# A change to a kernel

A Trainium2 kernel in Tile. Each change is traced through the code before it is run; then its result is given, and at the end why.

## The inputs

From the reference program:

~~~python
D_MODEL = 2048
BATCH = 1
SEQ = 256
DEPTH = 1
CONV_WIDTH = D_MODEL // 2
CONV_K = 3
HEAD_DIM = 128
ATTN_WIDTH = D_MODEL // 2
N_HEADS = ATTN_WIDTH // HEAD_DIM
D_FF = 4 * D_MODEL
BLOCK_Q = 128
EPS = 1e-6
SPLIT_SIZES = (CONV_WIDTH, CONV_WIDTH, CONV_WIDTH,
               ATTN_WIDTH, ATTN_WIDTH, ATTN_WIDTH,
               N_HEADS, D_MODEL, D_MODEL)
IN_COLS = sum(SPLIT_SIZES)
SPLIT_POINTS = tuple(int(v) for v in np.cumsum(SPLIT_SIZES)[:-1])
ATTN_WIDTH_2 = D_MODEL // 2
ATTN_HEAD_DIM = 128
N_ATTN_HEADS = ATTN_WIDTH_2 // ATTN_HEAD_DIM
SSM_WIDTH = D_MODEL - ATTN_WIDTH_2
SSM_HEAD_DIM = 64
N_SSM_HEADS = SSM_WIDTH // SSM_HEAD_DIM
N_SSM_GROUPS = 2
SSM_HEADS_PER_GROUP = N_SSM_HEADS // N_SSM_GROUPS
D_STATE = 128
SSM_CONV = 4
SSM_CHUNK = 256
SSM_CONV_CH = SSM_WIDTH + 2 * N_SSM_GROUPS * D_STATE
MOBA_BLOCK = 256
MOBA_TOPK = 3
MOBA_Q_CHUNK = 32
REL_BUCKETS = 32
REL_MAX_DIST = 128
FFN_DIM = 5632
FFN_CONV = 3
_drawn_inputs = setup_inputs
def setup_inputs(seed=0):
    out = dict(first_inputs(seed))
    for name, value in second_inputs(seed + 1).items():
        if name != "x":
            out[name + "_2"] = value
    return out
def setup_inputs(seed=0):
    import zlib
    import numpy as np
    out = dict(_drawn_inputs(seed))
    spreads = {}
    factors = {'g_mix': 2.786,
     'b_gate': 8.0,
     'g_mlp': 3.231,
     'g_final': 2.797,
     'b_ada_2': 3.964,
     'norm_mix_g_2': 3.108,
     'rel_bias_2': 3.818,
     'attn_norm_g_2': 5.19,
     'conv_ssm_b_2': 32.357,
     'd_skip_2': 196.433,
     'ssm_norm_g_2': 5.956,
     'norm_ffn_g_2': 3.938,
     'conv_ffn_b_2': 21.662}
    for name, (base, spread) in spreads.items():
        noise = np.random.default_rng([zlib.crc32(name.encode()), seed]).standard_normal(out[name].shape)
        drawn = base * np.exp(spread * noise) if base else spread * noise
        out[name] = __import__('jax').numpy.asarray(drawn.astype(out[name].dtype))
    for name, factor in factors.items():
        out[name] = (out[name] * factor).astype(out[name].dtype)
    return out
~~~

## The kernel

This version passes the check below. Parts that the changes do not touch are left out, as marked.

~~~python
from contextlib import ExitStack
import concourse.bass as bass
import concourse.tile as tile
from concourse import mybir
from concourse._compat import with_exitstack
F32 = mybir.dt.float32
FR = mybir.dt.float32r
AF = mybir.ActivationFunctionType
OP = mybir.AluOpType
AX = mybir.AxisListType
P = 128
S = 256
D = 2048
KT = D // P
EPS = 1e-6
# ... lines 16 to 18 left out
N_UP = 22
VEC = {}
_o = 0
for _n, _w in (("g_mix", 16), ("b_gate", 32), ("conv_w", 24), ("g_mlp", 16), ("b_ada", 96),
# ... lines 23 to 27 left out
NVEC = _o
@with_exitstack
def body(ctx: ExitStack, tc: tile.TileContext, x_d, vec_d, con_d, rel_d, relc_d, gfin_d, c_d, fg_d,
         wf_d, wdt_d, win_d, wco_d, wao_d, wmix_d, wff1_d, wff2_d, wada_d, win2_d, wout_d, wup_d,
         wdn_d, rscr, xscr, out):
    nc = tc.nc
    V, A, T, G = nc.vector, nc.scalar, nc.tensor, nc.gpsimd
    cp = ctx.enter_context(tc.tile_pool(name="cp", bufs=1))
    wp = ctx.enter_context(tc.tile_pool(name="wp", bufs=3))
    sb = ctx.enter_context(tc.tile_pool(name="sb", bufs=1))
    tp = ctx.enter_context(tc.tile_pool(name="tp", bufs=2))
    acc = ctx.enter_context(tc.tile_pool(name="acc", bufs=2, space=bass.MemoryType.PSUM))
    smp = ctx.enter_context(tc.tile_pool(name="smp", bufs=4, space=bass.MemoryType.PSUM))
    def bank(name):
        return smp.tile([P, 512], F32, tag="sm", name=name)
    def q4(shape, name, dt=F32):
        return sb.tile(shape, dt, tag="q4", bufs=6, name=name)
    def a8(name, dt=FR):
        return sb.tile([P, 8, S], dt, tag="a8", bufs=2, name=name)
    def r8(name, shape=(P, D)):
        return sb.tile(list(shape), F32, tag="r8", bufs=2, name=name)
    def act_tiles(name):
        hs = [sb.tile([P, 4, S], FR, tag="actH", bufs=4, name=f"{name}H{i}") for i in range(4)]
        ls = [sb.tile([P, 4, S], FR, tag="actL", bufs=4, name=f"{name}L{i}") for i in range(4)]
        return [(hs[i][:, k, :], ls[i][:, k, :]) for i in range(4) for k in range(4)]
    def act_chunk(name, i):
# ... lines 54 to 69 stand in the diff
    ones = con[:, 256:384]
    slow = con[:, 512:640]
    cmask = con[:, 640:1024]
# ... lines 73 to 79 stand in the diff
    mod = cp.tile([P, 96], F32, name="mod")
    def ada():
        i = n_ada[0]
        n_ada[0] += 1
        w = wp.tile([P, D], F32, tag="wraw", name=f"wada{i}")
# ... lines 85 to 154 stand in the diff
        G.tensor_tensor(dst, dst, mhalf[:, :w], op=OP.pow)
    def bcast_tok(r, name, square_too=False):
# ... lines 157 to 163 stand in the diff
        o = r8(name)
        for b in range(4):
            ps = bank(f"{name}p{b}")
            for k in range(4):
                i = 4 * b + k
                T.transpose(ps[:, k * P:(k + 1) * P], cols[:, i:i + 1].to_broadcast([P, P]), ident)
            A.activation(o[:, b * 512:(b + 1) * 512], ps, AF.Copy)
        return o
    def two(bc):
        return bc[:, None, :].to_broadcast([P, 2, S])
# ... lines 174 to 180 stand in the diff
    def t_chunk(src, i, gname, acts):
        h, l = act_chunk(gname, i)
        for b in range(2):
            ps = bank(f"tr{gname}{i}{b}")
            for k in range(2):
                kt = 4 * i + 2 * b + k
                for t in range(2):
                    T.transpose(ps[:, k * S + t * P:k * S + (t + 1) * P],
                                src[:, t, kt * P:(kt + 1) * P], ident)
            for k in range(2):
                kk = 2 * b + k
                kt = 4 * i + kk
                A.activation(h[:, kk, :], ps[:, k * S:(k + 1) * S], AF.Copy, scale=vc(gname, kt))
                V.scalar_tensor_tensor(l[:, kk, :], ps[:, k * S:(k + 1) * S], vc(gname, kt),
                                       h[:, kk, :].bitcast(F32), op0=OP.mult, op1=OP.subtract)
        acts.extend((h[:, k, :], l[:, k, :]) for k in range(4))
# ... lines 197 to 215 stand in the diff
                    tt = tp.tile([P, S], F32, tag="t1k", bufs=6, name="nt")
                    A.activation(h[:, kk, :], ps[:, k * S:(k + 1) * S], AF.Identity,
                                 bias=bv[:, kt:kt + 1], scale=av[:, kt:kt + 1])
                    V.tensor_scalar(tt, ps[:, k * S:(k + 1) * S], av[:, kt:kt + 1],
                                    bv[:, kt:kt + 1], op0=OP.mult, op1=OP.add)
                    V.tensor_tensor(l[:, kk, :], tt, h[:, kk, :].bitcast(F32), op=OP.subtract)
            acts.extend((h[:, k, :], l[:, k, :]) for k in range(4))
        return acts
    def log1p_exp_neg_abs(xt, n, name):
        e = cp.tile([P, n], F32, name=name + "e")
        V.scalar_tensor_tensor(e, xt, -1.0, xt, op0=OP.mult, op1=OP.max)
        A.activation(e, e, AF.Exp, scale=-1.0)
        s = cp.tile([P, n], F32, name=name + "s")
        V.tensor_scalar(s, e, 2.0, None, op0=OP.add)
        V.reciprocal(s, s)
        V.tensor_tensor(s, s, e, op=OP.mult)
        z = cp.tile([P, n], F32, name=name + "z")
        V.tensor_tensor(z, s, s, op=OP.mult)
        p = cp.tile([P, n], F32, name=name + "p")
        V.tensor_scalar(p, z, 1.0 / 17.0, None, op0=OP.mult)
        for d in (15, 13, 11, 9, 7, 5, 3):
            V.scalar_tensor_tensor(p, p, 1.0 / d, z, op0=OP.add, op1=OP.mult)
        V.tensor_scalar(s, s, 2.0, None, op0=OP.mult)
        V.scalar_tensor_tensor(p, p, 1.0, s, op0=OP.add, op1=OP.mult)
        return p
    def head(h, qT, kT, vt, hl, bias):
        sp = bank(f"s{h}")
        q, k = qT[:, hl, :], kT[:, hl, :]
        mm(sp[:, 0:P], q[:, 0:P], k[:, 0:P], True, bias is not None)
        mm(sp[:, P:3 * P], q[:, P:S], k, False, bias is not None)
        s = tp.tile([P, 384], F32, tag="t15", bufs=4, name="s_sb")
        if bias is None:
            sel = ident[0:8, h:h + 1].to_broadcast([8, P])
            mm(sp[:, 0:P], sel, negc[0:8, 0:P], False, True)
            mm(sp[:, P:3 * P], sel, negc[0:8, :], False, True)
            V.scalar_tensor_tensor(s[:, 0:P], sp[:, 0:P], cum[:, h:h + 1], cmask[:, 0:P],
                                   op0=OP.add, op1=OP.add)
            V.scalar_tensor_tensor(s[:, P:3 * P], sp[:, P:3 * P], cum[:, 8 + h:9 + h],
                                   cmask[:, P:3 * P], op0=OP.add, op1=OP.add)
        else:
            V.tensor_tensor(s[:, 0:P], sp[:, 0:P], bias[:, h, P:S], op=OP.add)
            V.tensor_tensor(s[:, P:3 * P], sp[:, P:3 * P], bias[:, h, :], op=OP.add)
        st = tp.tile([P, 6], F32, tag="st", bufs=4, name="st")
        for i, sl in enumerate((slice(0, P), slice(P, 3 * P))):
            V.tensor_reduce(st[:, i:i + 1], s[:, sl], axis=AX.X, op=OP.max, negate=True)
            A.activation(s[:, sl], s[:, sl], AF.Exp, bias=st[:, i:i + 1],
                         accum_out=st[:, 2 + i:3 + i])
        V.reciprocal(st[:, 4:6], st[:, 2:4])
        for i, sl in enumerate((slice(0, P), slice(P, 3 * P))):
            V.tensor_scalar(s[:, sl], s[:, sl], st[:, 4 + i:5 + i], None, op0=OP.mult)
        pp = bank(f"pt{h}")
        for i in range(3):
            T.transpose(pp[:, i * P:(i + 1) * P], s[:, i * P:(i + 1) * P], ident)
        pT = tp.tile([P, 384], F32, tag="t15", bufs=4, name="pT")
        A.activation(pT, pp[:, 0:384], AF.Copy)
        o = bank(f"o{h}")
# ... lines 272 to 278 stand in the diff
            ss_chunk(x_t[:, t, n * 512:(n + 1) * 512], ss0, t, n)
# ... lines 280 to 291 stand in the diff
    for t in range(2):
        V.scalar_tensor_tensor(fx[:, 8 * t:8 * t + 8], fps[:, 8 * t:8 * t + 8], rs0[:, t:t + 1], bf,
                               op0=OP.mult, op1=OP.add)
    flp = log1p_exp_neg_abs(fx, 16, "f")
    V.scalar_tensor_tensor(flp, fx, 0.0, flp, op0=OP.min, op1=OP.subtract)
    cps = bank("cps")
    mm(cps[:, 0:8], utri, flp[:, 0:8], True, True)
    mm(cps[:, 8:16], utri, flp[:, 8:16], False, False)
    mm(cps[:, 8:16], ones, flp[:, 0:8], False, True)
    cum = cp.tile([P, 16], F32, name="cum")
    A.activation(cum, cps[:, 0:16], AF.Copy)
    ncp = bank("ncp")
    for t in range(2):
# ... lines 305 to 352 stand in the diff
        ps = bblock(win_d, 6 + j, h1, f"q{j}")
        qT = q4([P, 4, S], f"qT{j}")
        for b in range(2):
            V.scalar_tensor_tensor(qT[:, 2 * b:2 * b + 2, :], pv(ps, b), SCALE, two(rbc),
                                   op0=OP.mult, op1=OP.mult)
        ps = bblock(win_d, 8 + j, h1, f"k{j}")
        kT = q4([P, 4, S], f"kT{j}")
        for b in range(2):
            V.tensor_tensor(kT[:, 2 * b:2 * b + 2, :], pv(ps, b), two(rbc), op=OP.mult)
# ... lines 362 to 368 stand in the diff
            A.activation(ath[:, h, :], o, AF.Copy)
            V.tensor_tensor(atl[:, h, :], o, ath[:, h, :].bitcast(F32), op=OP.subtract)
    at = [(ath[:, k, :], atl[:, k, :]) for k in range(8)]
    mg = []
    mgt = []
    gas = {}
    def attn_out(j):
        ps = bblock(wao_d, j, at, f"ao{j}")
        g = gas.pop(j)
        for b in range(2):
            sl = slice(4 * j + 2 * b, 4 * j + 2 * b + 2)
            gb = g[:, 2 * b:2 * b + 2, :]
            V.tensor_tensor(gb, pv(ps, b), gb, op=OP.mult)
            V.tensor_tensor(merged[:, sl, :], merged[:, sl, :], gb, op=OP.add)
    gas[0] = gate(16, 16, "ga0")
    gas[1] = gate(17, 20, "ga1")
    attn_out(0)
    gas[2] = gate(18, 24, "ga2")
    attn_out(1)
    gas[3] = gate(19, 28, "ga3")
    attn_out(2)
    attn_out(3)
    for j in range(4):
        h, l = act_chunk("mg", j)
        for b in range(2):
# ... lines 394 to 400 stand in the diff
    for n in range(4):
        cs = slice(n * 512, (n + 1) * 512)
        xr = q4([P, 2, 512], f"xr{n}")
# ... lines 404 to 410 stand in the diff
    V.tensor_reduce(rs1, ss1, axis=AX.X, op=OP.add)
    pow_rstd(rs1, rs1, 1.0 / D)
    rbm = bcast_tok(rs1, "rbm")
    gf_bc = r8("gf_bc")
    A.dma_start(gf_bc, gfin_d.partition_broadcast(P))
    ssa = cp.tile([P, 2, 4], F32, name="ssa")
    ssb = cp.tile([P, 2, 4], F32, name="ssb")
    xsv = xscr.rearrange("(t p) d -> p t d", p=P)
    def ff1(j):
        ps = bblock(wff1_d, j, h2, f"ff1_{j}")
        uh = q4([P, 4, S], f"uh{j}", FR)
# ... lines 422 to 428 stand in the diff
        return [(uh[:, k, :], ul[:, k, :]) for k in range(4)]
    def ff2(c, u, last):
        for n in range(4):
# ... lines 432 to 438 stand in the diff
                    ss_chunk(x1[:, t, cs], ssb, t, n)
            if last:
                A.dma_start(xsv[:, :, cs], x1[:, :, cs])
    us = {0: ff1(0), 1: ff1(1), 2: ff1(2)}
    for c in range(N_FF // 2):
        ff2(c, us.pop(2 * c) + us.pop(2 * c + 1), c == N_FF // 2 - 1)
        for j in (2 * c + 3, 2 * c + 4):
            if j < N_FF:
                us[j] = ff1(j)
    while n_ada[0] < 96:
        ada()
    V.tensor_tensor(mod, mod, vec[:, VEC["b_ada"]:VEC["b_ada"] + 96], op=OP.add)
    am = cp.tile([P, 16], F32, name="am")
    V.scalar_tensor_tensor(am, mod[:, 16:32], 1.0, vec[:, VEC["norm_mix_g"]:VEC["norm_mix_g"] + 16],
                           op0=OP.add, op1=OP.mult)
    af = cp.tile([P, 16], F32, name="af")
    V.scalar_tensor_tensor(af, mod[:, 64:80], 1.0, vec[:, VEC["norm_ffn_g"]:VEC["norm_ffn_g"] + 16],
                           op0=OP.add, op1=OP.mult)
    ra = cp.tile([P, 2], F32, name="ra")
# ... lines 458 to 468 stand in the diff
    relc = q4([32, 768], "relc")
    A.dma_start(relc, relc_d)
    rps = bank("rps")
    mm(rps[0:8, 0:384], rel, relc[:, 0:384], True, True)
    rsb = q4([8, 384], "rsb")
    V.tensor_tensor(rsb, rps[0:8, 0:384], relc[0:8, 384:768], op=OP.add)
    A.dma_start(rscr, rsb)
    toep = r8("toep", (P, 8, S))
    for b in range(2):
        fl = q4([P, 4, S], f"fl{b}")
        A.dma_start(fl, bass.AP(tensor=rscr.tensor, offset=rscr.offset + 4 * b * 384,
                                ap=[[1, P], [384, 4], [1, S]]))
        for k in range(2):
            tps = bank(f"tps{b}{k}")
            mm(tps, flip, fl[:, 2 * k:2 * k + 2, :].rearrange("p h c -> p (h c)"), True, True)
            A.activation(toep[:, 4 * b + 2 * k:4 * b + 2 * k + 2, :].rearrange("p h c -> p (h c)"),
                         tps, AF.Copy)
    def conv4(ps, ch0, name):
        y = q4([P, 4, S], name)
        for k in range(4):
            src = ps[:, k // 2, (k % 2) * S:(k % 2 + 1) * S]
            A.activation(y[:, k, :], src, AF.Identity, scale=vc("conv_ssm_w", 36 + ch0 + k),
                         bias=vc("conv_ssm_b", ch0 + k))
            for tap in (1, 2, 3):
                V.scalar_tensor_tensor(y[:, k, tap:], src[:, :S - tap],
                                       vc("conv_ssm_w", (3 - tap) * 12 + ch0 + k), y[:, k, tap:],
                                       op0=OP.mult, op1=OP.add)
        return y
    ps = bblock(win2_d, 10, h3, "bc")
    bc = conv4(ps, 8, "bcs")
    A.activation(bc, bc, AF.Silu)
    dps = small_proj(wdt_d, 16, h3, "wdt")
    dtx = cp.tile([P, 32], F32, name="dtx")
    for t in range(2):
        V.tensor_tensor(dtx[:, 16 * t:16 * t + 16], dps[:, 16 * t:16 * t + 16],
                        vec[:, VEC["dt_bias"]:VEC["dt_bias"] + 16], op=OP.add)
    dt = log1p_exp_neg_abs(dtx, 32, "dt")
    V.scalar_tensor_tensor(dt, dtx, 0.0, dt, op0=OP.max, op1=OP.add)
# ... lines 507 to 518 left out
    cat = sb.tile([P, KT, S], F32, tag="xs", name="cat")
    xhT = a8("xhT", F32)
    Xt = sb.tile([P, 2, 1024], F32, tag="a8", bufs=2, name="Xt")
    def ssm_x(j):
        ps = bblock(win2_d, 6 + j, h3, f"xs{j}")
        y = conv4(ps, 4 * j, f"xsc{j}")
        A.activation(xhT[:, 4 * j:4 * j + 4, :], y, AF.Silu)
        for t in range(2):
            xp = bank(f"xp{j}{t}")
            for k in range(4):
                T.transpose(xp[:, k * P:(k + 1) * P], xhT[:, 4 * j + k, t * P:(t + 1) * P], ident)
            o = 16 * t + 8 * j
            V.tensor_tensor(Xt[:, t, 512 * j:512 * j + 512].rearrange("p (h d) -> p h d", h=8),
                            xp.rearrange("p (h d) -> p h d", h=8),
                            dt[:, o:o + 8, None].to_broadcast([P, 8, 64]), op=OP.mult)
    def ssm_heads(j):
        for pr in range(4):
            yp = bank(f"yp{j}{pr}")
            for r in range(2):
                h = 8 * j + 2 * pr + r
                la = tp.tile([P, S], F32, tag="t1k", bufs=6, name="la")
# ... lines 540 to 542 left out
                dps = bank(f"dps{h}")
                mm(dps[:, 0:S], la[:, 0:P], uones, True, False)
                mm(dps[:, P:S], adt[:, 16 + h:17 + h].to_broadcast([P, P]), utri, False, True)
                mm(dps[:, S:384], la[:, P:S], utri, False, True)
                m = tp.tile([P, 384], F32, tag="t15", bufs=4, name="mx")
# ... lines 548 to 550 left out
                mm(o[:, 0:S], Xt[:, 0, h * 64:h * 64 + 64], m[:, 0:S], True, False)
                mm(o[:, P:S], Xt[:, 1, h * 64:h * 64 + 64], m[:, S:384], False, True)
            kt = 4 * j + pr
            V.scalar_tensor_tensor(cat[:, 8 + kt, :], xhT[:, kt, :], vc("d_skip", kt), yp[:, 0:S],
                                   op0=OP.mult, op1=OP.add)
    def rms_ch(k0, nk, inv_n, name):
        sacc = tp.tile([P, S], F32, tag="t1k", bufs=6, name=name + "a")
        for i in range(nk):
            if i == 0:
                A.activation(sacc, cat[:, k0, :], AF.Square)
            else:
                sq = tp.tile([P, S], F32, tag="t1k", bufs=6, name="sq")
# ... lines 563 to 572 stand in the diff
            kt = 4 * i + k
            V.scalar_tensor_tensor(cat[:, kt, :], cat[:, kt, :], vc(gname, kt - off), r,
                                   op0=OP.mult, op1=OP.mult)
        for b in range(2):
            split(h[:, 2 * b:2 * b + 2, :], l[:, 2 * b:2 * b + 2, :],
                  cat[:, 4 * i + 2 * b:4 * i + 2 * b + 2, :])
        acts.extend((h[:, k, :], l[:, k, :]) for k in range(4))
    ssm_x(0)
    ssm_x(1)
    ssm_heads(0)
    ssm_heads(1)
    for j in range(2):
        ps = bblock(win2_d, 0 + j, h3, f"q2{j}")
        qT = q4([P, 4, S], f"qT2{j}")
        for b in range(2):
            A.activation(qT[:, 2 * b:2 * b + 2, :], pv(ps, b), AF.Copy, scale=SCALE)
        ps = bblock(win2_d, 2 + j, h3, f"k2{j}")
        kT = q4([P, 4, S], f"kT2{j}")
        for b in range(2):
            A.activation(kT[:, 2 * b:2 * b + 2, :], pv(ps, b), AF.Copy)
# ... lines 593 to 599 stand in the diff
            V.tensor_copy(cat[:, h, :], o)
    ratt = rms_ch(0, 8, 1.0 / 1024, "ratt")
    gm_bc = bcast_cols(mod[:, 32:48], "gm_bc")
    rss = []
    for j in range(2):
        ps = bblock(win2_d, 8 + j, h3, f"z{j}")
        z = q4([P, 4, S], f"zs{j}")
        for b in range(2):
            A.activation(z[:, 2 * b:2 * b + 2, :], pv(ps, b), AF.Silu)
        sl = slice(8 + 4 * j, 12 + 4 * j)
        V.tensor_tensor(cat[:, sl, :], cat[:, sl, :], z, op=OP.mult)
        if j == 0:
            rss.append(rms_ch(8, 4, 1.0 / 512, "rss0"))
    ca = []
    cat_split(0, ratt, "attn_norm_g", 0, ca)
    cat_split(1, ratt, "attn_norm_g", 0, ca)
    cat_split(2, rss[0], "ssm_norm_g", 8, ca)
    cat_split(3, rms_ch(12, 4, 1.0 / 512, "rss1"), "ssm_norm_g", 8, ca)
    x3 = sb.tile([P, 2, D], F32, tag="xs", name="x3")
    ss3 = cp.tile([P, 2, 4], F32, name="ss3")
    for n in range(4):
        cs = slice(n * 512, (n + 1) * 512)
        xr = q4([P, 2, 512], f"x2r{n}")
# ... lines 623 to 630 stand in the diff
    rs3 = cp.tile([P, 2], F32, name="rs3")
    V.tensor_reduce(rs3, ss3, axis=AX.X, op=OP.add)
    pow_rstd(rs3, rs3, 1.0 / D)
    h4 = norm2(x3, rs3, af, mod[:, 48:64], "h4")
    gf2 = bcast_cols(mod[:, 80:96], "gf2")
    fg = r8("fg")
    A.dma_start(fg, fg_d.partition_broadcast(P))
    ss4 = cp.tile([P, 2, 4], F32, name="ss4")
    def up(j):
        ps = bblock(wup_d, j, h4, f"up{j}")
        u = q4([P, 4, S], f"vhl{j}", FR)
        uh, ul = u[:, 0:2, :], u[:, 2:4, :]
        y = q4([P, 4, S], f"up{j}s")
        for k in range(4):
            ch = 2 * j + k if k < 2 else 44 + 2 * j + k - 2
            src = ps[:, k // 2, (k % 2) * S:(k % 2 + 1) * S]
            A.activation(y[:, k, :], src, AF.Identity, scale=vc("conv_ffn_w", 176 + ch),
                         bias=vc("conv_ffn_b", ch))
            for tap in (1, 2):
                V.scalar_tensor_tensor(y[:, k, tap:], src[:, :S - tap],
                                       vc("conv_ffn_w", (2 - tap) * 88 + ch), y[:, k, tap:],
                                       op0=OP.mult, op1=OP.add)
        A.activation(y[:, 0:2, :], y[:, 0:2, :], AF.Silu)
        V.tensor_tensor(y[:, 0:2, :], y[:, 0:2, :], y[:, 2:4, :], op=OP.mult)
        split(uh, ul, y[:, 0:2, :])
        return [(uh[:, k, :], ul[:, k, :]) for k in range(2)]
    def down(c, u, last):
        for n in range(4):
# ... lines 659 to 674 stand in the diff
    pow_rstd(rs4, rs4, 1.0 / D)
# ... lines 676 to 683 stand in the diff
    import concourse.bacc as bacc
    from concourse.bass_utils import run_bass_kernel_spmd
    i = {k: np.asarray(v) for k, v in inputs.items()}
    def pack(w):
        k, n = w.shape
        w = w.reshape(k // 512, 4, P, n // 512, 512).transpose(3, 0, 2, 1, 4)
# ... lines 690 to 696 stand in the diff
        return np.broadcast_to(a.reshape(1, -1), (P, a.size))
    vec = {
        "g_mix": cols(i["g_mix"]), "b_gate": cols(i["b_gate"]), "conv_w": cols(i["conv_w"]),
        "g_mlp": cols(i["g_mlp"]), "b_ada": cols(i["b_ada_2"]),
        "norm_mix_g": cols(i["norm_mix_g_2"]), "attn_norm_g": cols(i["attn_norm_g_2"]),
        "conv_ssm_w": cols(i["conv_ssm_w_2"]), "conv_ssm_b": cols(i["conv_ssm_b_2"]),
        "d_skip": cols(np.repeat(i["d_skip_2"].reshape(-1), 64)),
        "ssm_norm_g": cols(i["ssm_norm_g_2"]), "norm_ffn_g": cols(i["norm_ffn_g_2"]),
        "conv_ffn_w": cols(i["conv_ffn_w_2"]), "conv_ffn_b": cols(i["conv_ffn_b_2"]),
        "dt_bias": rows(i["dt_bias_2"]), "b_f": rows(i["b_f"]), "a_log": rows(i["a_log_2"]),
    }
    f32 = np.float32
    ar = np.arange(P)
    up = (ar[:, None] <= ar[None, :]).astype(f32)
    con = np.zeros((P, 1152), f32)
    con[:, 0:128] = np.eye(P, dtype=f32)
    con[:, 128:256] = up
    con[:, 256:384] = 1.0
    con[:, 384:512] = up
    con[:, 512:640] = (ar[:, None] > ar[None, :]).astype(f32)
    cm = np.where(ar[None, :] <= ar[:, None], f32(0.0), f32(NEG))
    con[:, 640:768] = cm
    con[:, 896:1024] = cm
    con[:, 1024:1152] = np.eye(P, dtype=f32)[::-1]
    dist = 255 - np.arange(384)
    n_ = np.maximum(dist, 0)
    nf = np.maximum(n_, 16).astype(f32)
    large = 16 + (np.log(nf / f32(16)) / f32(np.log(8.0)) * f32(16)).astype(np.int32)
    bucket = np.where(n_ < 16, n_, np.minimum(large, 31))
    relc = np.zeros((32, 768), f32)
    relc[bucket, np.arange(384)] = 1.0
    relc[0:8, 384:] = np.where(dist >= 0, f32(0.0), f32(NEG))[None, :]
    w = i["w_in"][0]
    w2 = i["w_in_2"][0]
    wu = i["w_up_2"][0].reshape(D, 2, N_UP, 256).transpose(0, 2, 1, 3).reshape(D, 2 * 5632)
    arrays = {
        "x": np.ascontiguousarray(i["x"][0]),
# ... lines 734 to 756 left out
    feed, args = {}, []
    for name, a in arrays.items():
        feed["in_" + name] = a
        args.append(nc.dram_tensor("in_" + name, a.shape, F32, kind="ExternalInput").ap())
    args.append(nc.dram_tensor("rel_scratch", (8, 384), F32, kind="Internal").ap())
    args.append(nc.dram_tensor("x_scratch", (S, D), F32, kind="Internal").ap())
    args.append(nc.dram_tensor("out_0_dram", (1, S, D), F32, kind="ExternalOutput").ap())
# ... lines 764 to 767 left out
~~~

## The check

Each version is built for the chip and then run in the instruction-level simulator with its race detector on. The run must end, and the outputs must be finite and agree with the reference within bounds. A version can fail by a data race, a semaphore race, a deadlock, NaN or inf, wrong values, a read of memory that it has not written, or a refusal by the build. The simulator fills memory that was never written with NaN and refuses most reads of bytes that still belong to an earlier tile. Tile gives a tile its slot at its first write; tiles of one tag take their slots in the order in which the code first writes them, while other ready work may be reordered; a deadlock over slots is found when the kernel is built.

## Change 1, to the kernel above

~~~diff
--- before.py
+++ after.py
@@ -54,16 +54,15 @@
         h = sb.tile([P, 4, S], FR, tag="actH", bufs=4, name=f"{name}H{i}")
         l = sb.tile([P, 4, S], FR, tag="actL", bufs=4, name=f"{name}L{i}")
         return h, l
+    xv = x_d.rearrange("(t p) d -> p t d", p=P)
     x_t = sb.tile([P, 2, D], F32, tag="xs", name="x_t")
-    for t in range(2):
-        nc.sync.dma_start(x_t[:, t, :], x_d[t * P:(t + 1) * P, :])
+    ident = cp.tile([P, P], F32, name="ident")
+    A.dma_start(ident, con_d[:, 0:128])
+    nc.sync.dma_start(x_t[:, :, 0:512], xv[:, :, 0:512])
+    vec = cp.tile([P, NVEC], F32, name="vec")
+    A.dma_start(vec[:, 0:16], vec_d[:, 0:16])
     con = cp.tile([P, 1152], F32, name="con")
-    A.dma_start(con, con_d)
-    vec = cp.tile([P, NVEC], F32, name="vec")
-    A.dma_start(vec, vec_d)
     c_bc = r8("c_bc")
-    A.dma_start(c_bc, c_d.partition_broadcast(P))
-    ident = con[:, 0:128]
     uones = con[:, 128:384]
     utri = con[:, 128:256]
     gmask = con[:, 128:512]
@@ -73,7 +72,7 @@
     flip = con[:, 1024:1152]
     def vc(name, i):
         return vec[:, VEC[name] + i:VEC[name] + i + 1]
-    mhalf = cp.tile([P, S], F32, name="mhalf")
+    mhalf = cp.tile([P, 2], F32, name="mhalf")
     V.memset(mhalf, -0.5)
     n_ada = [0]
     n_pc = [0]
@@ -85,70 +84,81 @@
         nc.sync.dma_start(w, wada_d[i])
         V.scalar_tensor_tensor(w, w, 1.0, c_bc, op0=OP.mult, op1=OP.mult,
                                accum_out=mod[:, i:i + 1])
-    def piece(src):
+    def piece(src, parts=1):
         n_pc[0] += 1
         if n_ada[0] < 96 and n_pc[0] > 12 and n_ada[0] < (n_pc[0] - 12) * 0.45:
             ada()
         raw = wp.tile([P, 2048], F32, tag="wraw", name=f"wraw{n_pc[0]}")
-        nc.sync.dma_start(raw, src)
         h = wp.tile([P, 2048], FR, tag="wH", name=f"wH{n_pc[0]}")
-        A.activation(h, raw, AF.Copy)
         l = wp.tile([P, 2048], FR, tag="wL", name=f"wL{n_pc[0]}")
-        V.tensor_tensor(l, raw, h.bitcast(F32), op=OP.subtract)
+        w = 2048 // parts
+        for i in range(parts):
+            sl = slice(i * w, (i + 1) * w)
+            nc.sync.dma_start(raw[:, sl], src[:, sl])
+            A.activation(h[:, sl], raw[:, sl], AF.Copy)
+            V.tensor_tensor(l[:, sl], raw[:, sl], h[:, sl].bitcast(F32), op=OP.subtract)
         return h.rearrange("p (k n) -> p k n", k=4), l.rearrange("p (k n) -> p k n", k=4)
     def mm(o, l, r, first, last):
         T.matmul(o, l, r, start=first, stop=last, skip_group_check=True)
-    def bblock(W, nb, acts, name):
+    def bblock(W, nb, acts, name, pre=None, nk=None, parts=1):
         ps = acc.tile([P, 2, 512], F32, tag="acc", name=name)
-        nk = len(acts) // 4
+        nk = nk or len(acts) // 4
+        def o(n):
+            return ps[:, n // 2, (n % 2) * S:(n % 2 + 1) * S]
         for kg in range(nk):
-            h, l = piece(W[nb, kg])
-            for k in range(4):
-                xh, xl = acts[4 * kg + k]
-                for n in range(4):
-                    o = ps[:, n // 2, (n % 2) * S:(n % 2 + 1) * S]
-                    w = h[:, k, n * P:(n + 1) * P]
-                    mm(o, w, xh, kg == 0 and k == 0 and n % 2 == 0, False)
-                    mm(o, w, xl, False, False)
-            for k in range(4):
-                xh, xl = acts[4 * kg + k]
-                for n in range(4):
-                    o = ps[:, n // 2, (n % 2) * S:(n % 2 + 1) * S]
-                    mm(o, l[:, k, n * P:(n + 1) * P], xh, False, kg == nk - 1 and k == 3)
+            if pre is not None:
+                pre(kg)
+            h, l = piece(W[nb, kg], parts if kg == 0 else 1)
+            last = kg == nk - 1
+            xs = acts[4 * kg:4 * kg + 4]
+            def hi(k, n):
+                w = h[:, k, n * P:(n + 1) * P]
+                mm(o(n), w, xs[k][0], kg == 0 and k == 0 and n % 2 == 0, False)
+                mm(o(n), w, xs[k][1], False, False)
+            def lo(k, n):
+                mm(o(n), l[:, k, n * P:(n + 1) * P], xs[k][0], False, last and k == 3)
+            for ns in ((0, 1), (2, 3)) if last else (range(4),):
+                for f in (hi, lo):
+                    for k in range(4):
+                        for n in ns:
+                            f(k, n)
         return ps
     def ablock(W, nb, kgs, acts, name):
-        ps = acc.tile([P, 2, 512], F32, tag="acc", name=name)
+        ps = [bank(f"{name}_{t}") for t in range(2)]
         for i, kg in enumerate(kgs):
             h, l = piece(W[nb, kg])
-            for k in range(4):
-                xh, xl = acts[4 * i + k]
-                for t in range(2):
-                    ts = slice(t * P, (t + 1) * P)
-                    mm(ps[:, t, :], xh[:, ts], h[:, k, :], i == 0 and k == 0, False)
-                    mm(ps[:, t, :], xl[:, ts], h[:, k, :], False, False)
-            for k in range(4):
-                xh, xl = acts[4 * i + k]
-                for t in range(2):
-                    ts = slice(t * P, (t + 1) * P)
-                    mm(ps[:, t, :], xh[:, ts], l[:, k, :], False, i == len(kgs) - 1 and k == 3)
+            last = i == len(kgs) - 1
+            xs = acts[4 * i:4 * i + 4]
+            def hi(k, t):
+                ts = slice(t * P, (t + 1) * P)
+                mm(ps[t], xs[k][0][:, ts], h[:, k, :], i == 0 and k == 0, False)
+                mm(ps[t], xs[k][1][:, ts], h[:, k, :], False, False)
+            def lo(k, t):
+                mm(ps[t], xs[k][0][:, t * P:(t + 1) * P], l[:, k, :], False, last and k == 3)
+            for tt in ((0,), (1,)) if last else ((0, 1),):
+                for f in (hi, lo):
+                    for k in range(4):
+                        for t in tt:
+                            f(k, t)
         return ps
     def small_proj(w_d, n, acts, name):
-        raw = cp.tile([P, KT * n], F32, name=name + "raw")
-        A.dma_start(raw, w_d)
-        h = cp.tile([P, KT * n], FR, name=name + "h")
-        A.activation(h, raw, AF.Copy)
-        l = cp.tile([P, KT * n], FR, name=name + "l")
-        V.tensor_tensor(l, raw, h.bitcast(F32), op=OP.subtract)
-        ps = bank(name + "ps")
-        for k in range(KT):
-            xh, xl = acts[k]
-            for t in range(2):
-                o = ps[:, t * n:(t + 1) * n]
-                ts = slice(t * P, (t + 1) * P)
-                mm(o, xh[:, ts], h[:, k * n:(k + 1) * n], k == 0 and t == 0, False)
-                mm(o, xl[:, ts], h[:, k * n:(k + 1) * n], False, False)
-                mm(o, xh[:, ts], l[:, k * n:(k + 1) * n], False, k == KT - 1)
-        return ps
+        h, l = piece(w_d)
+        h = h.rearrange("p a (b n) -> p (a b) n", n=P)
+        l = l.rearrange("p a (b n) -> p (a b) n", n=P)
+        ps = bank(name + "c")
+        for f in range(2):
+            for k in range(KT):
+                if f == 0:
+                    mm(ps[:, 0:S], h[:, k, :], acts[k][0], k == 0, False)
+                    mm(ps[:, 0:S], h[:, k, :], acts[k][1], False, False)
+                else:
+                    mm(ps[:, 0:S], l[:, k, :], acts[k][0], False, k == KT - 1)
+        c = tp.tile([P, S], F32, tag="t1k", bufs=6, name=name + "s")
+        A.activation(c[0:n, :], ps[0:n, 0:S], AF.Copy)
+        tr = bank(name + "t")
+        for t in range(2):
+            T.transpose(tr[:, t * n:(t + 1) * n], c[0:n, t * P:(t + 1) * P], ident[0:n, 0:n])
+        return tr
     def pow_rstd(dst, ms_src, inv_n):
         V.tensor_scalar(dst, ms_src, inv_n, EPS, op0=OP.mult, op1=OP.add)
         w = dst.shape[-1]
@@ -157,7 +167,7 @@
         ps = bank(name + "p")
         for t in range(2):
             T.transpose(ps[:, t * P:(t + 1) * P], r[:, t:t + 1].to_broadcast([P, P]), ident)
-        bc = tp.tile([P, S], F32, tag="rbc", bufs=2, name=name)
+        bc = tp.tile([P, S], F32, tag="rbc", bufs=4, name=name)
         A.activation(bc, ps[:, :S], AF.Copy)
         return bc
     def bcast_cols(cols, name):
@@ -174,7 +184,7 @@
     def pv(ps, b):
         return ps[:, b, :].rearrange("p (n t) -> p n t", n=2)
     def junk():
-        return tp.tile([P, 512], F32, tag="t2k", bufs=3, name="junk")
+        return tp.tile([P, 512], F32, tag="t2k", bufs=4, name="junk")
     def split(h, l, src):
         A.activation(h, src, AF.Copy)
         V.tensor_tensor(l, src, h.bitcast(F32), op=OP.subtract)
@@ -197,19 +207,22 @@
     def ss_chunk(src, ssq, t, n):
         A.activation(junk(), src, AF.Square, accum_out=ssq[:, t, n:n + 1])
     def norm2(src, r, av, bv, name):
-        dg = tp.tile([P, 2, P], F32, tag="t1k", bufs=6, name=name + "dg")
-        for t in range(2):
-            V.tensor_scalar(dg[:, t, :], ident, r[:, t:t + 1], None, op0=OP.mult)
         acts = []
         for i in range(4):
             h, l = act_chunk(name, i)
+            xs = []
+            for t in range(2):
+                xc = tp.tile([P, 512], F32, tag="t2k", bufs=4, name="xc")
+                V.tensor_scalar(xc, src[:, t, i * 512:(i + 1) * 512], r[:, t:t + 1], None,
+                                op0=OP.mult)
+                xs.append(xc)
             for b in range(2):
                 ps = bank(f"tr{name}{i}{b}")
-                for k in range(2):
-                    kt = 4 * i + 2 * b + k
-                    for t in range(2):
-                        mm(ps[:, k * S + t * P:k * S + (t + 1) * P],
-                           src[:, t, kt * P:(kt + 1) * P], dg[:, t, :], k == 0 and t == 0, True)
+                for t in range(2):
+                    for k in range(2):
+                        kk = 2 * b + k
+                        T.transpose(ps[:, k * S + t * P:k * S + (t + 1) * P],
+                                    xs[t][:, kk * P:(kk + 1) * P], ident)
                 for k in range(2):
                     kk = 2 * b + k
                     kt = 4 * i + kk
@@ -272,7 +285,16 @@
         mm(o[:, 0:S], vt[:, 0, hl * P:(hl + 1) * P], pT[:, 0:S], True, False)
         mm(o[:, P:S], vt[:, 1, hl * P:(hl + 1) * P], pT[:, S:384], False, True)
         return o[:, 0:S]
-    A.activation(c_bc, c_bc, AF.Silu)
+    h1 = []
+    def feed(kg):
+        if kg:
+            cs = slice(kg * 512, (kg + 1) * 512)
+            nc.sync.dma_start(x_t[:, :, cs], xv[:, :, cs])
+        t_chunk(x_t, kg, "g_mix", h1)
+    cc0 = bblock(win_d, 2, h1, "cc0", pre=feed, nk=4, parts=4)
+    A.dma_start(con, con_d)
+    A.dma_start(vec[:, 16:], vec_d[:, 16:])
+    A.dma_start(c_bc, c_d.partition_broadcast(P))
     ss0 = cp.tile([P, 2, 4], F32, name="ss0")
     for n in range(4):
         for t in range(2):
@@ -280,12 +302,52 @@
     rs0 = cp.tile([P, 2], F32, name="rs0")
     V.tensor_reduce(rs0, ss0, axis=AX.X, op=OP.add)
     pow_rstd(rs0, rs0, 1.0 / D)
-    h1 = []
-    for i in range(4):
-        t_chunk(x_t, i, "g_mix", h1)
     rbc = bcast_tok(rs0, "rbc0")
     rbc2 = tp.tile([P, S], F32, tag="rbc2", bufs=1, name="rbc2")
     V.tensor_tensor(rbc2, rbc, rbc, op=OP.mult)
+    A.activation(c_bc, c_bc, AF.Silu)
+    cyh = a8("cyh")
+    cyl = a8("cyl")
+    for j in range(2):
+        ps = cc0 if j == 0 else bblock(win_d, 2 + j, h1, f"cc{j}")
+        ccs = q4([P, 4, S], f"ccs{j}")
+        for b in range(2):
+            V.tensor_tensor(ccs[:, 2 * b:2 * b + 2, :], pv(ps, b), two(rbc2), op=OP.mult)
+        ps = bblock(win_d, 4 + j, h1, f"cv{j}")
+        for b in range(2):
+            V.tensor_tensor(ccs[:, 2 * b:2 * b + 2, :], pv(ps, b), ccs[:, 2 * b:2 * b + 2, :],
+                            op=OP.mult)
+        y = q4([P, 4, S], f"y{j}")
+        for k in range(4):
+            ch = 4 * j + k
+            A.activation(y[:, k, :], ccs[:, k, :], AF.Copy, scale=vc("conv_w", 16 + ch))
+            for tap in (1, 2):
+                V.scalar_tensor_tensor(y[:, k, tap:], ccs[:, k, :S - tap],
+                                       vc("conv_w", (2 - tap) * 8 + ch), y[:, k, tap:],
+                                       op0=OP.mult, op1=OP.add)
+        V.tensor_tensor(y, y, rbc[:, None, :].to_broadcast([P, 4, S]), op=OP.mult)
+        ps = bblock(win_d, 0 + j, h1, f"cb{j}")
+        for b in range(2):
+            V.tensor_tensor(y[:, 2 * b:2 * b + 2, :], pv(ps, b), y[:, 2 * b:2 * b + 2, :],
+                            op=OP.mult)
+            sl = slice(4 * j + 2 * b, 4 * j + 2 * b + 2)
+            split(cyh[:, sl, :], cyl[:, sl, :], y[:, 2 * b:2 * b + 2, :])
+    cy = [(cyh[:, k, :], cyl[:, k, :]) for k in range(8)]
+    def gate(nb, off, name):
+        ps = bblock(win_d, nb, h1, name)
+        g = q4([P, 4, S], name + "s")
+        for b in range(2):
+            V.tensor_tensor(g[:, 2 * b:2 * b + 2, :], pv(ps, b), two(rbc), op=OP.mult)
+        for k in range(4):
+            A.activation(g[:, k, :], g[:, k, :], AF.Sigmoid, bias=vc("b_gate", off + k))
+        return g
+    merged = sb.tile([P, KT, S], F32, tag="xs", name="merged")
+    for j in range(4):
+        g = gate(12 + j, 4 * j, f"gc{j}")
+        ps = bblock(wco_d, j, cy, f"co{j}")
+        for b in range(2):
+            V.tensor_tensor(merged[:, 4 * j + 2 * b:4 * j + 2 * b + 2, :], pv(ps, b),
+                            g[:, 2 * b:2 * b + 2, :], op=OP.mult)
     fps = small_proj(wf_d, 8, h1, "wf")
     fx = cp.tile([P, 16], F32, name="fx")
     bf = vec[:, VEC["b_f"]:VEC["b_f"] + 8]
@@ -305,48 +367,6 @@
         T.transpose(ncp[0:8, t * P:(t + 1) * P], cum[:, 8 * t:8 * t + 8], ident)
     negc = cp.tile([8, S], F32, name="negc")
     A.activation(negc, ncp[0:8, 0:S], AF.Copy, scale=-1.0)
-    cyh = a8("cyh")
-    cyl = a8("cyl")
-    for j in range(2):
-        ps = bblock(win_d, 2 + j, h1, f"cc{j}")
-        ccs = q4([P, 4, S], f"ccs{j}")
-        for b in range(2):
-            V.tensor_tensor(ccs[:, 2 * b:2 * b + 2, :], pv(ps, b), two(rbc2), op=OP.mult)
-        ps = bblock(win_d, 4 + j, h1, f"cv{j}")
-        for b in range(2):
-            V.tensor_tensor(ccs[:, 2 * b:2 * b + 2, :], pv(ps, b), ccs[:, 2 * b:2 * b + 2, :],
-                            op=OP.mult)
-        y = q4([P, 4, S], f"y{j}")
-        for k in range(4):
-            ch = 4 * j + k
-            A.activation(y[:, k, :], ccs[:, k, :], AF.Copy, scale=vc("conv_w", 16 + ch))
-            for tap in (1, 2):
-                V.scalar_tensor_tensor(y[:, k, tap:], ccs[:, k, :S - tap],
-                                       vc("conv_w", (2 - tap) * 8 + ch), y[:, k, tap:],
-                                       op0=OP.mult, op1=OP.add)
-        V.tensor_tensor(y, y, rbc[:, None, :].to_broadcast([P, 4, S]), op=OP.mult)
-        ps = bblock(win_d, 0 + j, h1, f"cb{j}")
-        for b in range(2):
-            V.tensor_tensor(y[:, 2 * b:2 * b + 2, :], pv(ps, b), y[:, 2 * b:2 * b + 2, :],
-                            op=OP.mult)
-            sl = slice(4 * j + 2 * b, 4 * j + 2 * b + 2)
-            split(cyh[:, sl, :], cyl[:, sl, :], y[:, 2 * b:2 * b + 2, :])
-    cy = [(cyh[:, k, :], cyl[:, k, :]) for k in range(8)]
-    def gate(nb, off, name):
-        ps = bblock(win_d, nb, h1, name)
-        g = q4([P, 4, S], name + "s")
-        for b in range(2):
-            V.tensor_tensor(g[:, 2 * b:2 * b + 2, :], pv(ps, b), two(rbc), op=OP.mult)
-        for k in range(4):
-            A.activation(g[:, k, :], g[:, k, :], AF.Sigmoid, bias=vc("b_gate", off + k))
-        return g
-    merged = sb.tile([P, KT, S], F32, tag="xs", name="merged")
-    for j in range(4):
-        g = gate(12 + j, 4 * j, f"gc{j}")
-        ps = bblock(wco_d, j, cy, f"co{j}")
-        for b in range(2):
-            V.tensor_tensor(merged[:, 4 * j + 2 * b:4 * j + 2 * b + 2, :], pv(ps, b),
-                            g[:, 2 * b:2 * b + 2, :], op=OP.mult)
     ath = a8("ath")
     atl = a8("atl")
     for j in range(2):
@@ -362,7 +382,7 @@
         ps = ablock(win_d, 10 + j, range(4), h1, f"v{j}")
         vt = q4([P, 2, 512], f"vt{j}")
         for t in range(2):
-            A.activation(vt[:, t, :], ps[:, t, :], AF.Copy, scale=rs0[:, t:t + 1])
+            A.activation(vt[:, t, :], ps[t], AF.Copy, scale=rs0[:, t:t + 1])
         for hl in range(4):
             h = 4 * j + hl
             o = head(h, qT, kT, vt, hl, None)
@@ -394,7 +414,6 @@
             split(h[:, 2 * b:2 * b + 2, :], l[:, 2 * b:2 * b + 2, :],
                   merged[:, 4 * j + 2 * b:4 * j + 2 * b + 2, :])
         mg.extend((h[:, k, :], l[:, k, :]) for k in range(4))
-    xv = x_d.rearrange("(t p) d -> p t d", p=P)
     x1 = sb.tile([P, 2, D], F32, tag="xs", name="x1")
     ss1 = cp.tile([P, 2, 4], F32, name="ss1")
     h2 = []
@@ -404,7 +423,7 @@
         A.dma_start(xr, xv[:, :, cs])
         ps = ablock(wmix_d, n, range(4), mg, f"mix{n}")
         for t in range(2):
-            V.tensor_tensor(x1[:, t, cs], ps[:, t, :], xr[:, t, :], op=OP.add)
+            V.tensor_tensor(x1[:, t, cs], ps[t], xr[:, t, :], op=OP.add)
             ss_chunk(x1[:, t, cs], ss1, t, n)
         t_chunk(x1, n, "g_mlp", h2)
     rs1 = cp.tile([P, 2], F32, name="rs1")
@@ -422,7 +441,7 @@
         ul = q4([P, 4, S], f"ul{j}", FR)
         for b in range(2):
             sl = slice(2 * b, 2 * b + 2)
-            r = tp.tile([P, 2, S], F32, tag="t2k", bufs=3, name="ur")
+            r = tp.tile([P, 2, S], F32, tag="t2k", bufs=4, name="ur")
             V.scalar_tensor_tensor(r, pv(ps, b), 0.0, two(rbm), op0=OP.max, op1=OP.mult)
             A.activation(r, r, AF.Square)
             split(uh[:, sl, :], ul[:, sl, :], r)
@@ -432,7 +451,7 @@
             cs = slice(n * 512, (n + 1) * 512)
             ps = ablock(wff2_d, n, (2 * c, 2 * c + 1), u, f"ff2_{c}_{n}")
             for t in range(2):
-                V.tensor_tensor(x1[:, t, cs], ps[:, t, :], x1[:, t, cs], op=OP.add)
+                V.tensor_tensor(x1[:, t, cs], ps[t], x1[:, t, cs], op=OP.add)
                 if last:
                     ss_chunk(x1[:, t, cs], ssa, t, n)
                     V.tensor_tensor(x1[:, t, cs], x1[:, t, cs], gf_bc[:, cs], op=OP.mult)
@@ -458,11 +477,11 @@
     V.tensor_reduce(ra, ssa, axis=AX.X, op=OP.add)
     rb = cp.tile([P, 2], F32, name="rb")
     V.tensor_reduce(rb, ssb, axis=AX.X, op=OP.add)
+    re = cp.tile([P, 2], F32, name="re")
+    V.tensor_scalar(re, ra, EPS / D, EPS * EPS, op0=OP.mult, op1=OP.add)
+    V.scalar_tensor_tensor(rb, rb, 1.0 / D, re, op0=OP.mult, op1=OP.add)
+    G.tensor_tensor(rb, rb, mhalf, op=OP.pow)
     pow_rstd(ra, ra, 1.0 / D)
-    V.tensor_tensor(rb, rb, ra, op=OP.mult)
-    V.tensor_tensor(rb, rb, ra, op=OP.mult)
-    pow_rstd(rb, rb, 1.0 / D)
-    V.tensor_tensor(rb, rb, ra, op=OP.mult)
     h3 = norm2(x1, rb, am, mod[:, 0:16], "h3")
     rel = cp.tile([32, 8], F32, name="rel")
     A.dma_start(rel, rel_d)
@@ -563,10 +582,11 @@
                 A.activation(sq, cat[:, k0 + i, :], AF.Square)
                 V.tensor_tensor(sacc, sacc, sq, op=OP.add)
         ps = bank(name + "p")
-        mm(ps[:, 0:S], ones, sacc, True, True)
-        r = tp.tile([P, S], F32, tag="t1k", bufs=6, name=name + "r")
-        pow_rstd(r, ps[:, 0:S], inv_n)
-        return r
+        for t in range(2):
+            mm(ps[:, t:t + 1], sacc[:, t * P:(t + 1) * P], ones[:, 0:1], t == 0, True)
+        r = cp.tile([P, 2], F32, name=name + "r")
+        pow_rstd(r, ps[:, 0:2], inv_n)
+        return bcast_tok(r, name + "b")
     def cat_split(i, r, gname, off, acts):
         h, l = act_chunk("cat", i)
         for k in range(4):
@@ -593,7 +613,7 @@
         ps = ablock(win2_d, 4 + j, range(4), h3, f"v2{j}")
         vt = q4([P, 2, 512], f"vt2{j}")
         for t in range(2):
-            A.activation(vt[:, t, :], ps[:, t, :], AF.Copy)
+            A.activation(vt[:, t, :], ps[t], AF.Copy)
         for hl in range(4):
             h = 4 * j + hl
             o = head(h, qT, kT, vt, hl, toep)
@@ -623,8 +643,8 @@
         A.dma_start(xr, xsv[:, :, cs])
         ps = ablock(wout_d, n, range(4), ca, f"wo{n}")
         for t in range(2):
-            tm = tp.tile([P, 512], F32, tag="t2k", bufs=3, name="tm")
-            V.tensor_tensor(tm, ps[:, t, :], gm_bc[:, cs], op=OP.mult)
+            tm = tp.tile([P, 512], F32, tag="t2k", bufs=4, name="tm")
+            V.tensor_tensor(tm, ps[t], gm_bc[:, cs], op=OP.mult)
             V.scalar_tensor_tensor(x3[:, t, cs], xr[:, t, :], ra[:, t:t + 1], tm,
                                    op0=OP.mult, op1=OP.add)
             ss_chunk(x3[:, t, cs], ss3, t, n)
@@ -659,16 +679,19 @@
             cs = slice(n * 512, (n + 1) * 512)
             ps = ablock(wdn_d, n, (c,), u, f"dn{c}_{n}")
             for t in range(2):
-                tm = tp.tile([P, 512], F32, tag="t2k", bufs=3, name="tm")
-                V.tensor_tensor(tm, ps[:, t, :], gf2[:, cs], op=OP.mult)
+                tm = tp.tile([P, 512], F32, tag="t2k", bufs=4, name="tm")
+                V.tensor_tensor(tm, ps[t], gf2[:, cs], op=OP.mult)
                 V.tensor_tensor(x3[:, t, cs], x3[:, t, cs], tm, op=OP.add)
                 if last:
                     ss_chunk(x3[:, t, cs], ss4, t, n)
+                    V.tensor_tensor(x3[:, t, cs], x3[:, t, cs], fg[:, cs], op=OP.mult)
     us = {0: up(0), 1: up(1), 2: up(2)}
     for c in range(N_UP // 2):
+        if c == N_UP // 2 - 2:
+            us[N_UP - 1] = up(N_UP - 1)
         down(c, us.pop(2 * c) + us.pop(2 * c + 1), c == N_UP // 2 - 1)
         for j in (2 * c + 3, 2 * c + 4):
-            if j < N_UP:
+            if j < N_UP - 1:
                 us[j] = up(j)
     rs4 = cp.tile([P, 2], F32, name="rs4")
     V.tensor_reduce(rs4, ss4, axis=AX.X, op=OP.add)
@@ -676,8 +699,10 @@
     for t in range(2):
         for n in range(2):
             cs = slice(n * 1024, (n + 1) * 1024)
-            V.scalar_tensor_tensor(x3[:, t, cs], x3[:, t, cs], rs4[:, t:t + 1], fg[:, cs],
-                                   op0=OP.mult, op1=OP.mult)
+            if n == 0:
+                A.activation(x3[:, t, cs], x3[:, t, cs], AF.Copy, scale=rs4[:, t:t + 1])
+            else:
+                V.tensor_scalar(x3[:, t, cs], x3[:, t, cs], rs4[:, t:t + 1], None, op0=OP.mult)
             nc.sync.dma_start(out[0, t * P:(t + 1) * P, cs], x3[:, t, cs])
 def kernel(**inputs):
     import numpy as np
@@ -690,7 +715,9 @@
         return np.ascontiguousarray(w).reshape(n // 512, k // 512, P, 2048)
     def packs(w):
         k, n = w.shape
-        return np.ascontiguousarray(w.reshape(KT, P, n).transpose(1, 0, 2)).reshape(P, KT * n)
+        o = np.zeros((P, KT, P), w.dtype)
+        o[:, :, :n] = w.reshape(KT, P, n).transpose(1, 0, 2)
+        return o.reshape(P, KT * P)
     def cols(a):
         return a.reshape(-1, P).T
     def rows(a):
~~~

### Trace

1. Hunks in order.
- Loads: `ident` becomes its own `cp` tile, `x_t` loads by 512-column chunks, `vec[:, 0:16]` comes first, and the `con` and `c_bc` DMAs leave this place.
- `mhalf` shrinks to [P, 2].
- `piece` gains `parts`. `bblock` gains `pre`, `nk`, `parts` and a new loop order. `ablock` moves from the `acc` pool to two `sm` banks.
- `small_proj` goes through `piece`, a copy and two transposes; `packs` pads to [P, 2048].
- Tag `rbc` goes 2→4 and `t2k` 3→4.
- `norm2` scales into `xc` and transposes.
- `cc0` with `feed` runs first; the conv/gate block moves ahead of `fps`.
- Consumers read `ps[t]`. `rb` has a new formula. `rms_ch` returns a [P, 2] statistic broadcast by `bcast_tok`.
- `fg` is multiplied inside `down`, `up(21)` moves earlier, and the final scaling is split between ACT and VectorE.

2. First reads after the moved loads. Is anything read before its DMA? `feed(0)` transposes `x_t[:, t, 0:512]` with `ident` and scales by `vc("g_mix", 0..3)`. `x_t[:, :, 0:512]`, `ident` and `vec[:, 0:16]` are all issued earlier, and `g_mix` is the first entry at offset 0, width 16. For kg=3 `feed` loads columns 1536:2048 before `t_chunk` reads kt 12..15. `con` is only sliced until `cps`, after its DMA. `vec[:, 16:]` is first read at `conv_w`, after its DMA too. `bcast_tok` needs `ident` alone.

3. `c_bc`: `ada` needs its Silu. The guard needs `n_pc[0] > 12`; `cc0` uses pieces 1 to 4, and Silu is written before piece 5. The `r8` write order stays c_bc, gf_bc, toep, gm_bc, gf2, fg.

4. `piece` with parts=4: w=512, slices 0:512 through 1536:2048, each loaded, copied and subtracted before the matmuls read it. All 2048 columns are covered. `wraw`, `wH` and `wL` keep three slots each.

5. `bblock`: does a start clear a neighbour's bits? At kg=0 with nk=4, hi(0,0) starts bank 0, hi(0,1) does not start and finds clear bits, hi(0,2) starts bank 1, hi(0,3) overwrites. That agrees with the Trainium skill's PSUM page: a start clears the bits of its whole bank on the quadrants it writes (here all four), and later writers without a start overwrite where clear. On the last kg only the order differs: n 0,1 then 2,3. nk is 4 or 2 (`cy`, `at`), so first and last never coincide. `hi` and `lo` run in the iteration that defines them, so their closures see the right `h`, `xs`. `xs = acts[4 * kg:...]` is sliced after `pre(kg)` extends `h1`.

6. `ablock`: each t owns a bank, and i=0,k=0 starts it. With kgs=(c,) the order is all of t=0, then t=1, each starting at k=0. Can four `sm` banks jam? Two hold an ablock, drained by `vt`, `x1` or `tm` before `head` or `t_chunk` writes further banks; a second ablock takes the other two. `cc0` sits in one of two `acc` slots while `rbc2` is formed, which uses only `sm`.

7. `small_proj`: `packs` gives [P, 16, 128] with n valid columns, flattened to 2048. `h` is [P,4,512], seen again as [P,16,128] with stride 128. ps[:, 0:256] is (outputs × tokens), a single start at k=0. Rows 0:n are copied to `c`, and each transposes [n,128] against `ident[0:n, 0:n]` into tr[:, t*n:(t+1)*n]. Readers take 8t or 16t columns, which match. Unwritten rows of `c` are never read. Callers of `packs` are in the left-out lines; the two `small_proj` weights match its shape.

8. `mhalf` width: `pow_rstd` slices `[:, :w]`. Printed destinations rs0, rs1, ra, rs3, rs4 and the new `r` are [P,2]. The old [P,S] user in `rms_ch` is gone. The GpSimd pow on `rb` has only SBUF operands.

9. `norm2`: xs[t] = src·r per token, transposed at kk=2b+k into k*S+t*P, the same layout as `t_chunk`. Two `xc` of four `t2k` slots per i are released by the transposes.

10. `rb`: the old value is ra·(ssb·ra²/D+EPS)^-½ = (ssb/D + EPS/ra²)^-½. EPS/ra² = EPS·(ssa/D+EPS) = ssa·EPS/D + EPS². `re` is exactly that, computed before `pow_rstd(ra, ...)` overwrites `ra`. Equal.

11. `rms_ch`: sacc [channels, 128 tokens] against ones [P,1] gives token sums in column t. t=0 starts; t=1 lands on cleared bits and overwrites. `pow_rstd` has one PSUM input, allowed on VectorE. `bcast_tok` returns [P,S] as before. `rbc` tiles in order are rbc0, rbm, ratt, rss0, rss1; the fifth needs rbc0, long released. If the three `r` share one slot, each is read out by its broadcast first.

12. `up(21)`: does q4 (6 slots) run out? At c=9 the live tiles are the u of 18, 19, 20; y21 and u21 make five, given free-pool slots. Every pair is consumed: c=8 makes 19, 20; c=9 makes 21; c=10 pops 20, 21. `j < N_UP - 1` stops a duplicate.

13. Final scaling: `ss_chunk` reads x3 before the fg multiply writes it, and Tile orders this write after read. Then rs4 scales both halves, columns 0:1024 on ACT and 1024:2048 on VectorE. The product is the old one.

14. Space: added are ident 512, rbc 2048, t2k 2048 and about 100 bytes; removed are mhalf 1016 and small_proj tiles of 3072 to 4608. Net is between about −0.9 and +0.7 KB. Large tiles: sb 106496, wp 73728, tp about 25700, cp about 14300, near 220.3 KB. The earlier version sums to about the same, above 212992, so the builder's bound must be higher; the 229376 active bytes leave about 9 KB.

15. Weighing: no fault was met. The riskiest new access is the early `up(21)` in q4, closed by only three u tiles being live; next is the late `con` load, closed by its DMA preceding `cps`. The forecast is a pass.

Verdict before the run: it passes the check (chance of passing: 87 in 100).

### Result

The version deadlocked.

~~~text
DeadlockException: Deadlock detected!
Tile g_mlpH0_5973 (needed by I-5980, InstActivation from kernel.py::203) is waiting for a slot of tag 'actH' of pool 'sb' (bufs=4); all of that tag's slots are held by mgH0_5811, mgH1_5817, mgH2_5823, mgH3_5829.
Tile wH109_6247 (needed by I-6250, InstActivation from kernel.py::98) is waiting for a slot of tag 'wH' of pool 'wp' (bufs=3); all of that tag's slots are held by wH106_6154, wH107_6184, wH108_6217.
Tile mix2_0_6148 (needed by I-6159, InstMatmult from kernel.py::102) is waiting for a slot of tag 'sm' of pool 'smp' (bufs=4); all of that tag's slots are held by trg_mlp00_5975, trg_mlp01_5984, trg_mlp10_6128, trg_mlp11_6137.
Tile wraw112_6369 (needed by I-6372, InstDMACopy from kernel.py::97) is waiting for a slot of tag 'wraw' of pool 'wp' (bufs=3); all of that tag's slots are held by wraw109_6246, wraw110_6309, wraw111_6339.
If the tiles on a line above must be live at the same time, raise bufs= for their tag or give some of them another tag.
  line 791, in kernel: with tile.TileContext(nc) as tc:
~~~

## Trying a fix

Step 6 missed a lifetime. The `actH` line says `g_mlpH0` waits for a slot while `mgH0` to `mgH3` hold all four; each is read by every `ablock(wmix_d, n, range(4), mg, ...)` through n=3. `t_chunk(x1, n, "g_mlp", h2)` in the same loop writes two `sm` banks per n, drained only into that tile. After n=0 and n=1, `trg_mlp00` to `trg_mlp11` hold all four banks, so on the `sm` line `mix2_0` finds none and `mg` is never released. The `wH` and `wraw` lines are stalled prefetches. The change set this off with `ps = [bank(f"{name}_{t}") for t in range(2)]`; before, `ablock` wrote `acc`. A repair must write every mix bank before a `g_mlp` bank. Moving the chunks behind the loop does so and keeps the new `ablock`; the other printed `norm2` and `cat_split` calls already follow the last reader.

~~~diff
--- before.py
+++ after.py
@@ -426,4 +426,5 @@
             V.tensor_tensor(x1[:, t, cs], ps[t], xr[:, t, :], op=OP.add)
             ss_chunk(x1[:, t, cs], ss1, t, n)
+    for n in range(4):
         t_chunk(x1, n, "g_mlp", h2)
     rs1 = cp.tile([P, 2], F32, name="rs1")
~~~

All eight mix banks are now first written before any `g_mlp` bank, and each drains into `x1`. When the transposes start, the last reader of `mg` no longer depends on them, so `actH` and `actL` free up. `x1` stays whole until `ff2`, and the values are the same. No space is added. The remaining risk is a second fault behind this one, in the later `sm` users, the early `up(21)` or the left-out lines; the printed orders show none. Chance of passing: 85 in 100.

The patched version passed the check.

The pass confirms that the order of first writes in the mix loop closed the cycle; the patched version was not run on a chip. The patch cures the fault and keeps the new `ablock`. It gives up the overlap of early `g_mlp` transposes with later mix blocks. "Drained only into that tile" is false: `act_chunk(gname, i)` makes a new `h` and `l` per n. "Must" is too strong: mix accumulators in `acc` would also break the cycle.

## Why change 1 failed

The deciding rule, from the message and the check: a tile waits while all slots of its tag are held, and first writes within one tag keep code order. So banks that can be emptied only into slots not yet free close a cycle when they hold every slot of their own tag and the work that frees those slots still needs one of them. Here the two banks of n=0 left room for the mix blocks of n=1; the two of n=1 filled the tag. Before the change the same `t_chunk` call stood in the loop, but the mix blocks accumulated in `acc`, outside that queue.

On a chip. The build stops while the instructions are being ordered, so no program exists and nothing reaches a chip.

The trace in hindsight. Step 6 went wrong. It asked whether "four `sm` banks" can jam and answered that an ablock's two are "drained by `vt`, `x1` or `tm` before `head` or `t_chunk` writes further banks". That covers the ablock's banks only. It never asked what drains the banks that `t_chunk` writes itself, or whether the operands of the later mix blocks hold the slots needed for that.

Step 15 then named `up(21)` and the late `con` load as riskiest and left the mix loop out.

Step 14 infers a builder bound above the about 208 KiB usable that the Trainium skill's SBUF page gives. The message says nothing of that sum, but the patched version only moves a call and passed with the same SBUF tiles, which bears out the step's conclusion that they fit. The trace named no fault at all.

To carry over. When a change moves an accumulator into a PSUM tag shared with other tiles, count the banks that can be held at once, and check what empties each bank of that tag, and whether that evacuation waits on a slot held by operands the later accumulations still read.
